# A change to a kernel

A Trainium2 kernel in raw Bass. Each change is traced through the code before it is run; then its result is given, and at the end why.

## The inputs

From the reference program:

~~~python
D_MODEL = 1024
BATCH = 1
SEQ = 512
DEPTH = 1
CHUNK = 64
QBLOCK = 128
SB_HEADS = 8
SB_HEAD_DIM = 64
SB_WIDTH = SB_HEADS * SB_HEAD_DIM
HG_HEADS = 8
HG_KDIM = 64
HG_VDIM = 64
HG_WIDTH = HG_HEADS * HG_KDIM
HG_VWIDTH = HG_HEADS * HG_VDIM
N_BRANCHES = 2
N_GROUPS = 4
EXPERTS_PER_GROUP = 4
N_EXPERTS = N_GROUPS * EXPERTS_PER_GROUP
TOP_K_INNER = 2
D_EXPERT = 512
IN_COLS = 3 * SB_WIDTH + 2 * HG_WIDTH + 2 * HG_VWIDTH + N_BRANCHES * D_MODEL
EPS = 1e-6
MEM_LEN = 256
RET_HEADS = 8
RET_DK = 64
RET_DV = 64
RET_CHUNK = 128
RET_WIDTH = RET_HEADS * RET_DV
RET_THETA_BASE = 10000.0
DIFF_HEADS = 4
DIFF_DQK = 64
DIFF_DV = 2 * DIFF_DQK
DIFF_WIDTH = DIFF_HEADS * DIFF_DV
Q_BLOCK = 128
MIX_WIDTH = RET_WIDTH + DIFF_WIDTH
RET_QK_COLS = RET_HEADS * RET_DK
DIFF_QK_COLS = DIFF_HEADS * 2 * DIFF_DQK
IN_SIZES = (RET_QK_COLS, RET_QK_COLS, RET_WIDTH, RET_WIDTH, DIFF_QK_COLS, DIFF_QK_COLS, DIFF_WIDTH)
XATTN_HEADS = 4
XATTN_DH = D_MODEL // XATTN_HEADS
def setup_inputs(seed=0):
    out = dict(first_inputs(seed))
    for name, value in second_inputs(seed + 1).items():
        if name != "x":
            out[name + "_2"] = value
    return out
def setup_inputs(seed=0):
    import zlib
    import numpy as np
    out = dict(_drawn_inputs(seed))
    spreads = {}
    factors = {'hg_norm_g': 3.816,
     'b_router_group': 3.286,
     'b_router_expert': 4.951,
     'diff_q_gain_2': 5.593,
     'diff_k_gain_2': 4.491,
     'diff_subln_2': 6.119,
     'group_scale_2': 4.301,
     'norm_x_2': 8.0,
     'norm_mem_2': 8.0,
     'xq_gain_2': 8.0,
     'xk_gain_2': 8.0,
     'norm_ffn_2': 13.956}
    for name, (base, spread) in spreads.items():
        noise = np.random.default_rng([zlib.crc32(name.encode()), seed]).standard_normal(out[name].shape)
        drawn = base * np.exp(spread * noise) if base else spread * noise
        out[name] = __import__('jax').numpy.asarray(drawn.astype(out[name].dtype))
    for name, factor in factors.items():
        out[name] = (out[name] * factor).astype(out[name].dtype)
    return out
~~~

## The kernel

This version passes the check below. Parts that the changes do not touch are left out, as marked.

~~~python
from contextlib import ExitStack
import numpy as np
import concourse.bass as bass
from concourse import mybir
F32 = mybir.dt.float32
F32R = mybir.dt.float32r
I32 = mybir.dt.int32
U8 = mybir.dt.uint8
ALU = mybir.AluOpType
ACT = mybir.ActivationFunctionType
AX = mybir.AxisListType.X
P = 128
# ... lines 13 to 16 left out
NE = 16
# ... lines 18 to 32 left out
    def then_inc(self, *_):
        return self
class Counts:
# ... lines 36 to 39 left out
    def mark(self, name, *events, by=1):
        self.n[name] = self.n.get(name, 0) + by
        for e in events:
            assert e not in self.now, e
            self.now[e] = (name, self.n[name])
        return self.sem(name), by
    def at(self, event):
        if event is None or self.known is None:
            return None, 0
        name, value = self.known[event]
# ... lines 50 to 133 left out
    def buf(self, use):
        return self.aps[self.place.get(use, 0) % len(self.aps)]
# ... lines 136 to 158 left out
def staggered(items, width, every=1):
    active, items, turn = [], list(items), 0
    while items or active:
        turn += 1
        if items and len(active) < width and turn % every == 0:
# ... lines 164 to 238 left out
def build(nc, t, force_dense=False):
    ctx = ExitStack()
    with ctx:
        _build(nc, t, ctx, force_dense)
def _build(nc, t, ctx, force_dense):
# ... lines 244 to 249 left out
    at, mark, newest = counts.at, counts.mark, counts.newest
# ... lines 251 to 324 left out
    def plan_slot(w, k0, nk, n0, n, part):
# ... lines 326 to 328 left out
        s.src = w[k0 * P:(k0 + nk) * P, n0:n0 + n].rearrange("(k p) n -> p k n", p=P)
# ... lines 330 to 448 left out
    td3 = tdram.rearrange("(i p) d -> p i d", p=P)
    rt = rest(156, 12)
    rt_at = [0]
    def rtile(*shape):
        n = int(np.prod(shape))
        a = rt[:, rt_at[0]:rt_at[0] + n]
        rt_at[0] += n
        assert rt_at[0] <= 12 * KB
        if len(shape) == 2:
            return a.rearrange("p (a b) -> p a b", b=shape[1])
        if len(shape) == 3:
            return a.rearrange("p (a b c) -> p a b c", b=shape[1], c=shape[2])
        return a
    lg, gm, ge, gs_ = rtile(NT, 20), rtile(NT), rtile(NT, 4), rtile(NT)
    prod, ein, m1, m2 = rtile(NT, 4, 4), rtile(NT, 4), rtile(NT), rtile(NT)
    fg, sel1, sel2 = rtile(NT, 4), rtile(NT, 4), rtile(NT, 4)
    fgw, sel1w, sel2w = rtile(NT), rtile(NT), rtile(NT)
    k1, k2, both, c1 = rtile(NT, 4, 4), rtile(NT, 4, 4), rtile(NT, 16), rtile(NT, 16)
    pb, cm, fl, pp, pf = rtile(NT, 16), rtile(1), rtile(1), rtile(NT, 16), rtile(NT, 2)
    w1, w2 = stat(NT), stat(NT)
    comb = stat(64).rearrange("p (i e) -> p i e", i=NT)
    mem3 = rest(168, 8).rearrange("p (i d) -> p i d", i=2)
    kn = mem3
    mT = [on_k(x[:, :]) for x in (YH, YL)]
    kTm = on_k(rest(120, 8))
    v_m = rest(128, 8).rearrange("p (i d) -> p i d", i=2)
    mscr = ring(split(rest(136, 8), 2) + scratch2,
                [("sq", "nm", 0), ("sq", "nm", 1), ("cp", "nm", 0), ("q", "nm", 0, 0), ("q", "nm", 0, 1),
                 ("cp", "nm", 1), ("q", "nm", 1, 0), ("q", "nm", 1, 1)] + [("hn", f"xk{n}", i) for n in range(2) for i in range(2)])
    NM = ("nm", 2, 2, [mem3[:, i, :] for i in range(2)], mscr, mscr, sc("nmem"), mT, stat(2), stat(2))
    xss = stat(16)
    XG = ring(split(rest(176, 8), 2), [("xg", e) for e in range(NE)])
    XT = [[on_k(XTF[:, (2 * q + n) * 4 * KB:(2 * q + n + 1) * 4 * KB]) for q in range(2)] for n in range(2)]
    AT = [[ATF[:, (2 * q + n) * 2 * KB:(2 * q + n + 1) * 2 * KB] for q in range(2)] for n in range(2)]
    SG = split(rest(184, 4), 2)
    OB = split(R1[:, 0:8 * KB], 2)
    od = odram.rearrange("(s e) d -> s e d", e=NE)
    YB = [rest(136 + 4 * i, 4) for i in range(8)]
    AD = [by4(x) for x in split(rest(136, 16), 2)]
    SGD = by4(rest(152, 8))
    xr = x1
    h2 = hT
    fgb, lamb, lp = rest(168, 4), rest(172, 1), rest(173, 1)[:, 0:128]
    gains = stat(KT)
    scratch3 = ring(split(rest(176, 16), 4), [("q", "n2", *x) for x in rows2])
    spare = split(rest(152, 16), 4)
    row, ss1, r1, ss2_, r2 = (stat(NT) for _ in range(5))
    lsum, dgain = stat(4), stat(4)
    nlam = lsum[:, 3:4]
    mixT = on_k(R1[:, :])
    dqT, dkT, dv, rqT, rkT, rv, rg = (four(k) for k in (104, 112, 136, 144, 152, 160, 168))
    w_small = rest(176, 16)
    wk_mem = split(w_small[:, 0:8 * KB], 4)
    wk = ring(wk_mem, [("hn", x, i) for x in ("dq", "dk") for i in range(NT)])
    wp = ring(split(w_small[:, 8 * KB:16 * KB], 4), [("wp", x, i) for x in ("dq", "dk", "rq", "rk") for i in range(NT)]
              + [(x, p) for p in range(4) for x in ("kz", "rST", "rsq")])
    wkr = ring(wk_mem, [("rw", p, hh) for p in range(4) for hh in range(2)])
    dss, dst_, rss = stat(64), stat(32), stat(32)
    cos, sin = by4(cc("cos")), by4(cc("sin"))
    rot = rest(192, 2)
    g_chunk = const_arrays()[2]
    up = cc("upto").unsqueeze(1).to_broadcast([P, 4, P])
    scratch4 = ring(split(rest(176, 16), 4), [("q", "n3", *x) for x in rows2] + [("sq", "n3", i) for i in range(NT)])
    ssx, rowx, qss = stat(NT), stat(NT), stat(16)
    qTx = on_k(rest(136, 16))
    wxs = ring(split(rest(160, 8), 4), [("wx", n, i) for n in range(2) for i in range(NT)])
    wxq = ring(split(rest(168, 8), 4), [("hn", f"xq{n}", i) for n in range(2) for i in range(NT)])
    wxw = ring(split(rest(104, 16), 8))
    xst = [stat(4) for _ in range(4)]
    oT = [by4(x[:, :]) for x in (OH, OL)]
    PT = [rest(152, 4), rest(156, 4)]
    scratch5 = ring(split(R1[:, 0:8 * KB], 2), norm_order("n4", NT, 2))
    tmp5 = ring(split(R1[:, 8 * KB:16 * KB], 4), [("q", "n4", *x) for x in rows2])
    N4 = ("n4", NT, 2, [xr[:, i, :] for i in range(NT)], scratch5, tmp5, sc("nffn"), h2, stat(NT), stat(NT))
    aT = [x[:, :].rearrange("p (f n) -> p f n", f=FT) for x in (AFH, AFL)]
    sgp = ring(split(R1[:, 0:16 * KB], 8), [("sg", f) for f in range(FT)])
    od3 = t["out"][0].rearrange("(i p) d -> p i d", p=P)
    def halves(src, k0):
        return [x[:, k0:k0 + 4, :] for x in src]
    class Steps:
        def __init__(self):
            self.n = 0
    def tensor(pe):
        def turn(tag, i, src, event, frees=None):
            for half in range(2):
                b, old = banks.use("main", (tag, i, half))
                pe.wait_ge(*at(event))
                pe.wait_ge(*at(old))
                for k in range(4):
                    x = pe.transpose(cols(b, k), cols(src, 4 * half + k), ident)
                ev = [(tag, "t", i, half)]
                if half and frees:
                    ev.append(("free", frees))
                x.then_inc(*mark("pe_turned", *ev))
        def turn4(b, src):
            for c in range(4):
                x = pe.transpose(cols(b, c), cols(src, c), ident)
            return x
        def seg(name, src, ready, way=""):
            c0, nk, nj, feat = SEG[name]
            bs = [banks.use("main", (way + name, j)) for j in range(nj)]
            for k in range(nk):
                c = c0 + k
                hi, lo = chunk(CHH, c), chunk(CHL, c)
                for j in range(nj):
                    b, old = bs[j]
                    if k == 0:
                        pe.wait_ge(*at(old))
                    pe.wait_ge(*at(ready(k, j)))
                    pe.wait_ge(*at((way, "lo", c)))
                    js = slice(j * P, (j + 1) * P)
                    if feat:
                        l, r = (hi[:, js], lo[:, js]), [x[:, k, :] for x in src]
                    else:
                        l, r = [x[:, k, js] for x in src], (hi, lo)
                    pe.matmul(b[:, 0:r[0].shape[1]], l[0], r[0], k == 0, False)
                    pe.matmul(b[:, 0:r[0].shape[1]], l[1], r[0], False, False)
                    m = pe.matmul(b[:, 0:r[0].shape[1]], l[0], r[1], False, k == nk - 1)
                    ev = []
                    if k == nk - 1:
                        ev.append(("full", way + name, j))
                    if j == nj - 1:
                        ev.append((way, "done", c))
                    if ev:
                        m.then_inc(*mark(way + "pe_dense", *ev))
                    yield
        def rows_of(tag):
            return lambda k, j: (tag, "lo", j, 1)
        def all_of(tag, nt=NT):
            return lambda k, j: (tag, "lo", nt - 1, 1)
        pe.wait_ge(*at("ident"))
        for i in range(NT):
            turn("n1", i, scratch1.buf(("cp", "n1", i)), ("n1", "c", i), ("cp", "n1", i))
        drain(seg("q_sb", hT, all_of("n1")))
        drain(seg("k_sb", hT, all_of("n1")))
        drain(seg("v_sb", hT, rows_of("n1")))
        def sb_item(h, i):
            pr, po, nk, dg = h // 2, 64 * (h % 2), (i + 1) * P, slice(i * P, (i + 1) * P)
            z, old = banks.use("zp", ("z", h, i))
            pe.wait_ge(*at(("q_sb", pr)))
            pe.wait_ge(*at(("k_sb", pr)))
            pe.wait_ge(*at(old))
            pe.matmul(z[:, 0:nk], q_sb[po:po + 64, pr, dg], k_sb[po:po + 64, pr, 0:nk], True, True).then_inc(
                *mark("pe_sb", ("sbz", h, i)))
            yield from pause(3 + SB[0] + SB[1])
            b, old = banks.use("tp", ("sbt", h, i))
            pe.wait_ge(*at(("sba", h, i)))
            pe.wait_ge(*at(old))
            a = sbA.buf(("sbA", h, i))
            for j in range(i + 1):
                x = pe.transpose(cols(b, j), cols(a, j), ident)
            x.then_inc(*mark("pe_sb", ("sbt", h, i), ("free", ("sbA", h, i))))
            yield from pause(1 + SB[2])
            d = sbD.buf(("sbD", h, i))
            pe.wait_ge(*at(("sbd", h, i)))
            pe.wait_ge(*at(("v_sb", i)))
            if h > 1:
                pe.wait_ge(*at(("y_sb", h - 2)))
            for j in range(i + 1):
                m = pe.matmul(psum[7][po:po + 64, dg], v_sb[:, j, h * 64:(h + 1) * 64], cols(d, j), j == 0, j == i)
            m.then_inc(*mark("pe_sb", ("sbo", h, i), ("free", ("sbD", h, i))))
        sb_gen = staggered([sb_item(h, i) for h, i in sb_items], SB[3], SB[4])
        w3 = chain(seg("q_hg", hT, all_of("n1")), seg("f_hg", hT, all_of("n1")), seg("v_hg", hT, rows_of("n1")),
                   seg("g_hg", hT, rows_of("n1")), seg("gs0", hT, all_of("n1")))
        interleave(pe.stepping(w3), sb_gen)
        drain(sb_gen)
        ends = Steps()
        def hg_begin(p):
            yield
        def hg_level(p, n):
            yield from pause(HG_LEVEL[0] + 1 + HG_LEVEL[1] if n < 7 else 3)
            if n < 7:
                l = r = KQ.buf(("K", p, n))
            else:
                l, r = k_hg[:, p, :], q_hg[:, p, :]
            for hh in range(2):
                b, old = banks.use("zp", ("hgs", p, n, hh))
# ... lines 626 to 630 left out
                ev = [("hgs", p, n, hh)]
                if hh and n < 7:
                    ev.append(("free", ("K", p, n)))
                m.then_inc(*mark("pe_hg", *ev))
            yield from pause(HG_LEVEL[2] + 1)
        def hg_end(p):
# ... lines 637 to 642 left out
            turn4(b, work.buf(("Kd", p))).then_inc(*mark("pe_hg", ("hgt", p), ("free", ("Kd", p))))
# ... lines 644 to 650 left out
                m = pe.matmul(cols(b, c), cols(kt, c), v_hg[:, c, p * P:(p + 1) * P], True, True)
            m.then_inc(*mark("pe_hg", ("hgu", p), ("free", ("Kt", p))))
            yield from pause(1 + HG_END[2])
            b, old = banks.use("op", ("hgo", p))
            q, s, sp = work.buf(("Q", p)), work.buf(("ST", p)), SCP.buf(("S", p))
            pe.wait_ge(*at(("hgc", p, 7, 1)))
            pe.wait_ge(*at(("hgv", p)))
            pe.wait_ge(*at(("v_hg", 3)))
            pe.wait_ge(*at(old))
            if p == 0:
                pe.wait_ge(*at(("y_sb", 7)))
            for c in range(4):
                if c:
                    pe.matmul(cols(b, c), cols(q, c), cols(s, c - 1), True, False)
                for hh in range(2):
                    m = pe.matmul(b[:, c * P + 64 * hh:c * P + 64 * hh + 64], sp[:, hh * 512 + c * P:hh * 512 + (c + 1) * P],
                                  v_hg[:, c, p * P + 64 * hh:p * P + 64 * hh + 64], c == 0, c == 0 or hh == 1)
            m.then_inc(*mark("pe_hg", ("hgo", p), ("free", ("S", p)), ("free", ("Q", p)), ("free", ("ST", p))))
            yield from pause(3)
            b, old = banks.use("tp", ("hgy", p))
            pe.wait_ge(*at(("hgn", p)))
            pe.wait_ge(*at(old))
            turn4(b, work.buf(("sq", p))).then_inc(*mark("pe_hg", ("hgy", p), ("free", ("sq", p))))
            yield
        hg_gen = staggered(hg_items(hg_begin, hg_level, hg_end), 4, HG_EVERY)
        interleave(seg("gs1", hT, all_of("n1")), hg_gen)
        interleave(chain(seg("gh0", hT, all_of("n1")), seg("gh1", hT, all_of("n1"))), hg_gen)
        def hg_split():
            yield from pause(4)
        def gates_on():
            while ends.n < 4:
                yield
        w3 = chain(gates_on(), *(seg(f"bs{n}", y_sb, lambda k, j: ("y_sb", 2 * k + 1)) for n in range(2)))
        hg_gen = chain(hg_gen, hg_split())
        interleave(pe.stepping(w3), hg_gen)
        pe.flush()
        drain(hg_gen)
        drain(pe.stepping(chain(*(seg(f"bh{n}", y2, lambda k, j: ("y2", k)) for n in range(2)))))
        for n in range(2):
            drain(pe.stepping(seg(f"wo{n}", mgT, lambda k, j: ("mg", k))))
        for i in range(NT):
            turn("tT", i, tn[:, i, :], ("tn", i))
        b, old = banks.use("main", "logits")
        pe.wait_ge(*at(old))
        for name in ("wr", "wr2"):
            pe.wait_ge(*at(name))
        for i in range(NT):
            pe.wait_ge(*at(("tT", "c", i, 1)))
            for k in range(KT):
                m = pe.matmul(b[:, i * 20:(i + 1) * 20], tT[:, k, i * P:(i + 1) * P], wr[:, k, :], k == 0, k == KT - 1)
        m.then_inc(*mark("pe_route", "logits"))
        b, old = banks.use("main", "ranks")
        pe.wait_ge(*at("both"))
        pe.wait_ge(*at(old))
        for i in range(NT):
            for j in range(i + 1):
                pe.matmul(b[:, i * 16:(i + 1) * 16], ones if j < i else cc("before"), both[:, j, :], j == 0, j == i)
        for j in range(NT):
            m = pe.matmul(b[:, 64:80], ones, both[:, j, :], j == 0, j == NT - 1)
        m.then_inc(*mark("pe_route", "ranks"))
        for i in range(2):
            turn("nm", i, mscr.buf(("cp", "nm", i)), ("nm", "c", i), ("cp", "nm", i))
        def k_turn(n, i):
            b, old = banks.use("tp", ("kt", n, i))
            pe.wait_ge(*at((f"xk{n}", "n", i)))
            pe.wait_ge(*at(old))
            turn4(b, kn[:, i, n * 512:(n + 1) * 512]).then_inc(*mark("pe_turned", ("kt", n, i)))
        def seg_turned(name, src, ready, then):
            at_end = SEG[name][1] - 1
            n, nj = 0, SEG[name][2]
            for _ in seg(name, src, ready):
                if n // nj == at_end:
                    pe.postpone(PD[0] + PD[1] + PD[2], lambda j=n % nj: then(j))
                n += 1
                yield
        for n in range(2):
            drain(pe.stepping(seg_turned(f"xk{n}", mT, rows_of("nm"), lambda i, n=n: k_turn(n, i))))
        pe.flush()
        def v_mem(way):
            for n in range(2):
                drain(seg(f"xv{n}", mT, rows_of("nm"), way))
        def sparse():
            def turn_x(e):
                turn("x", e, XG.buf(("xg", e)), ("xg", e), ("xg", e))
            def times(b, pairs, w0, event, *more):
                n = len(pairs)
                for k in range(0, n, 2):
                    w = w0 + k // 2
                    pe.wait_ge(*at(("wlo", w)))
                    hi, lo = wide(0, w), wide(1, w)
                    for q in range(2):
                        l = pairs[k + q]
                        pe.matmul(b, l[0], hi[:, q, :], k + q == 0, False)
                        pe.matmul(b, l[1], hi[:, q, :], False, False)
                        m = pe.matmul(b, l[0], lo[:, q, :], False, k + q == n - 1)
                    ev = [("wdone", w)] + ([event, *more] if k + 2 == n else [])
                    m.then_inc(*mark("pe_expert", *ev))
            turn_x(0)
            w = 0
            for e in range(NE + 1):
                if e < NE:
                    bg, old_g = banks.use("main", ("bg", e))
                    bu, old_u = banks.use("main", ("bu", e))
                    pairs = [[q[:, k, :] for q in XT[e % 2]] for k in range(KT)]
                    pe.wait_ge(*at(("xlo", e, 1)))
                    pe.wait_ge(*at(old_g))
                    times(bg, pairs, w, ("mg", "e", e))
                    pe.wait_ge(*at(old_u))
                    times(bu, pairs, w + 4, ("mu", "e", e))
                    w += 8
                    if e + 1 < NE:
                        turn_x(e + 1)
                if e > 0:
                    s = SG[(e - 1) % 2]
                    b, old = banks.use("tp", ("ta", e - 1))
                    pe.wait_ge(*at(("gu", e - 1)))
                    pe.wait_ge(*at(old))
                    turn4(b, s).then_inc(*mark("pe_turned", ("ta", e - 1)))
                    pairs = [[cols(q, k) for q in AT[(e - 1) % 2]] for k in range(4)]
                    for n in range(2):
                        b, old = banks.use("zp", ("down", e - 1, n))
                        pe.wait_ge(*at(("alo", e - 1)))
                        pe.wait_ge(*at(old))
                        times(b, pairs, w, ("md", e - 1, n))
                        w += 2
            v_mem("sp_")
            pe.wait_ge(*at(("full", "sp_xv1", 1)))
            pe.nop().then_inc(sem("join_pe"), 1)
        def dense():
            s0 = 0
            for e in range(NE + 1):
                if e < NE:
                    for which in range(2):
                        w = moe_slots[s0:s0 + 2]
                        s0 += 2
                        for f in range(4):
                            b, old = banks.use("main", ("dg", e, which, f))
                            pe.wait_ge(*at(old))
                            pe.wait_ge(*at(("tT", "c", NT - 1, 1)))
                            for k in range(KT):
                                pe.wait_ge(sem(f"w_land{w[k // 4].i}"), w[k // 4].landed)
                                m = pe.matmul(b, w[k // 4].ap[:, k % 4, f * P:(f + 1) * P], tT[:, k, :], k == 0, k == KT - 1)
                            m.then_inc(*mark("de_pe", ("dg", e, which, f)))
                if e > 0:
                    a = AD[(e - 1) % 2]
                    for n in range(2):
                        w = moe_slots[s0]
                        s0 += 1
                        pe.wait_ge(sem(f"w_land{w.i}"), w.landed)
                        pe.wait_ge(*at(("da", e - 1, 3)))
                        for i in range(NT):
                            b, old = banks.use("zp", ("dd", e - 1, n, i))
                            pe.wait_ge(*at(old))
                            for f in range(4):
                                m = pe.matmul(b, a[:, f, i * P:(i + 1) * P], w.ap[:, f, :], f == 0, f == 3)
                            m.then_inc(*mark("de_pe", ("dd", e - 1, n, i)))
            v_mem("de_")
            pe.wait_ge(*at(("full", "de_xv1", 1)))
            pe.nop().then_inc(sem("join_pe"), 1)
        state = banks.state()
        def again():
            banks.back_to(state)
        fork(pe, dense, sparse, again)
        banks.holder.clear()
        for i in range(NT):
            turn("n2", i, xr[:, i, :], None)
        def d_turn(x, i):
            b, old = banks.use("tp", ("tp", x, i))
            pe.wait_ge(*at((x, "n", i)))
            pe.wait_ge(*at(old))
            turn4(b, wp.buf(("wp", x, i))).then_inc(*mark("pe_turned", ("tp", x, i), ("free", ("wp", x, i))))
        for x in ("dq", "dk"):
            drain(pe.stepping(seg_turned(x, h2, rows_of("n2"), lambda i, x=x: d_turn(x, i))))
        drain(pe.stepping(seg("dv", h2, rows_of("n2"))))
        pe.flush()
        def df_item(h, i):
            nk, dg = (i + 1) * P, slice(i * P, (i + 1) * P)
            for c in range(2):
                b, old = banks.use("zp", ("dz", h, i, c))
                pe.wait_ge(*at(("dkT", NT - 1)))
                pe.wait_ge(*at(old))
                cs = slice(64 * c, 64 * c + 64)
                pe.matmul(b[:, 0:nk], dqT[cs, h, dg], dkT[cs, h, 0:nk], True, True).then_inc(
                    *mark("pe_df", ("dz", h, i, c)))
            yield from pause(DF[0] + DF[1] + DF[2] + DF[3])
            b, old = banks.use("tp", ("dt", h, i))
            w0 = wk.buf(("E", h, i, 0))
            pe.wait_ge(*at(("dfa", h, i)))
            pe.wait_ge(*at(old))
            for j in range(i + 1):
                x = pe.transpose(cols(b, j), cols(w0, j), ident)
            x.then_inc(*mark("pe_df", ("dt", h, i), ("free", ("E", h, i, 0))))
            yield from pause(DF[4])
            b, old = banks.use("op", ("do", h, i))
            w = wk.buf(("dT", h, i))
            pe.wait_ge(*at(("dfT", h, i)))
            pe.wait_ge(*at(("dv", i)))
            pe.wait_ge(*at(old))
            for j in range(i + 1):
                m = pe.matmul(b[:, 0:P], cols(w, j), dv[:, j, h * P:(h + 1) * P], j == 0, j == i)
            m.then_inc(*mark("pe_df", ("do", h, i), ("free", ("dT", h, i))))
# ... lines 852 to 871 left out
        def rt_item(p):
# ... lines 873 to 913 left out
            turn4(b, wp.buf(("rsq", p))).then_inc(*mark("pe_rt", ("ry", p), ("free", ("rsq", p))))
# ... lines 915 to 919 left out
        for i in range(NT):
            turn("n3", i, xr[:, i, :], ("x3", i, 1))
        def q_turn(n, i):
# ... lines 923 to 925 left out
            turn4(b, wxs.buf(("wx", n, i))).then_inc(*mark("pe_turned", ("qt", n, i), ("free", ("wx", n, i))))
# ... lines 927 to 969 left out
        for i in range(NT):
            turn("n4", i, scratch5.buf(("cp", "n4", i)), ("n4", "c", i), ("cp", "n4", i))
# ... lines 972 to 978 left out
    def scalar(act):
# ... lines 980 to 1004 left out
        def evac_to(name, dst, at_, event, scale=1.0, after=None):
            def evac(j):
                act.wait_ge(*at(("full", name, j)))
                act.wait_ge(*at(after))
                act.copy(dst[:, at_ + j, :], banks.ap((name, j)), scale=scale).then_inc(
                    *mark("act_evac", (event, at_ + j), ("free", (name, j))))
            return evac
        def squares(tag, n, src, ring_, ss, event):
            b = ring_.buf(("sq", tag, n))
            act.wait_ge(*at(event))
            act.wait_ge(*at(ring_.old(("sq", tag, n))))
            act.activation(b, src, ACT.Square, accum=ss[:, n:n + 1]).then_inc(
                *mark("act_norm", (tag, "sq", n), ("free", ("sq", tag, n))))
        def hi_of(tag, i, half, src, dst):
            act.wait_ge(*at((tag, "g", i, half)))
            act.copy(dst[:, 4 * half:4 * half + 4, i * P:(i + 1) * P], by4(src[:, 0:512])).then_inc(
# ... lines 1021 to 1041 left out
        def head_squares(name, i, src, ring_):
# ... lines 1043 to 1045 left out
            act.activation(q[:, 0:512], src, ACT.Square).then_inc(*mark("act_norm", (name, "sq", i)))
        act.dma_start(smalls[:, :], t["smalls"]).then_inc(*mark("d_s", "smalls", by=16))
        act.dma_start(x3[:, 0, :], xd[:, 0, :]).then_inc(*mark("d_x0", ("x", 0), by=16))
        act.dma_start(ident, t["consts"][:, 0:P]).then_inc(*mark("d_id", "ident", by=16))
        for i in range(1, NT):
            act.dma_start(x3[:, i, :], xd[:, i, :]).then_inc(*mark(f"d_x{i}", ("x", i), by=16))
        act.dma_start(consts[:, P:cn], t["consts"][:, P:cn]).then_inc(*mark("d_c", "consts", by=16))
        act.dma_start(masks_f, t["masks"]).then_inc(*mark("d_m", "masks_f", by=16))
# ... lines 1054 to 1096 left out
        for made, event, dst in (("qc", "qh", q_hg), ("gc", "gh", g_hg)):
            for i in range(4):
                act.wait_ge(*at((made, i)))
                act.activation(dst[:, i, :], dst[:, i, :], ACT.Silu).then_inc(*mark("act_hg", (event, i)))
# ... lines 1101 to 1137 left out
        def gates_on():
            while ends.n < 4:
                yield
            for first, made, event, dst in ((0, "gsc", "sigs", sig_s), (2 * KT, "ghc", "sigh", sig_h)):
                for f in range(KT):
                    def sig(made=made, event=event, dst=dst, f=f):
                        act.wait_ge(*at((made, f)))
                        act.activation(dst[:, f, :], dst[:, f, :], ACT.Sigmoid).then_inc(*mark("act_evac", (event, f)))
# ... lines 1146 to 1152 left out
        act.dma_start(xb, xd).then_inc(*mark("d_x2", "xb", by=16))
# ... lines 1154 to 1166 left out
        act.dma_start(g2b, t["ln2_row"].to_broadcast([P, D])).then_inc(*mark("d_g2", "g2b", by=16))
# ... lines 1168 to 1172 left out
        act.dma_start(wr[:, :, 0:4], t["w_router_group"][0].rearrange("(k p) n -> p k n", p=P)).then_inc(*mark("d_wr", "wr", by=16))
        act.dma_start(wr[:, :, 4:20], t["w_router_expert"][0].rearrange("(k p) n -> p k n", p=P)).then_inc(*mark("d_wr2", "wr2", by=16))
        act.dma_start(bias[:, 0:4], t["b_router_group"].to_broadcast([P, 4])).then_inc(*mark("d_br", "br", by=16))
        act.dma_start(bias[:, 4:20], t["b_router_expert"].to_broadcast([P, 16])).then_inc(*mark("d_br2", "br2", by=16))
        for i in range(NT):
            act.wait_ge(*at(("tn", i)))
            act.dma_start(td3[:, i, :], tn[:, i, :]).then_inc(*mark(f"d_t{i}", ("td", i), by=16))
# ... lines 1180 to 1188 left out
        act.dma_start(mem3, t["mem_2"][0].rearrange("(i p) d -> p i d", p=P)).then_inc(*mark("d_mem", "mem", by=16))
# ... lines 1190 to 1202 left out
        def sparse():
# ... lines 1204 to 1223 left out
            for e in range(NE + 1):
                if e < NE:
                    times(w, 4)
                    act.wait_ge(*at(("mg", "e", e)))
                    act.wait_ge(*at(("ta", e - 2) if e > 1 else None))
# ... lines 1229 to 1234 left out
                if e > 0:
                    act.wait_ge(*at(("ta", e - 1)))
                    act.wait_ge(*at(("md", e - 3, 1) if e > 2 else None))
                    act.copy(AT[(e - 1) % 2][0], banks.ap(("ta", e - 1))).then_inc(*mark("sp_act", ("ahi", e - 1)))
# ... lines 1239 to 1247 left out
                    act.dma_start(od[:, e - 1, :], O).then_inc(*mark(f"d_od{e % 2}", ("od", e - 1), by=16))
# ... lines 1249 to 1265 left out
        act.dma_start(fgb, t["final_g"].to_broadcast([P, D])).then_inc(*mark("d_fg", "fgb", by=16))
        act.dma_start(lamb, t["diff_lambda_2"].to_broadcast([P, 256])).then_inc(*mark("d_lam", "lamb", by=16))
# ... lines 1268 to 1341 left out
        def split_to(k, event):
            act.wait_ge(*at(event))
# ... lines 1344 to 1410 left out
    def vector(dve):
# ... lines 1412 to 1462 left out
        def head_norm(name, i, dst, ss, nh, w, ring_, after=None, by=None):
# ... lines 1464 to 1466 left out
            if by is None:
                x = dve.tensor_copy(dst, b)
            else:
                dve.wait_ge(*at(by[1]))
                x = dve.ts(dst, b, by[0], None, ALU.mult)
# ... lines 1472 to 1571 left out
        def hg_end(p):
# ... lines 1573 to 1587 left out
            for c in range(3):
                for hh in range(2):
# ... lines 1590 to 1597 left out
                    ev = [("hgv", p), ("free", ("hgu", p))] if (c, hh) == (2, 1) else []
                    x.then_inc(*mark("dve_hg", ("hgv", p, c, hh), *ev))
# ... lines 1600 to 1680 left out
        def first_of(o, w, src, top):
            own(dve.tt(o, src, over(top), ALU.is_equal))
# ... lines 1683 to 1721 left out
        own(dve.ts(fl, cm, -1.0 if force_dense else float(CAP), None, ALU.is_gt))
# ... lines 1723 to 1728 left out
        def k_turned(n, i):
            b = banks.ap(("kt", n, i))
            dve.wait_ge(*at(("kt", n, i)))
            for hh in range(2):
                ev = [("kt", n, i, "out"), ("free", ("kt", n, i))] + (["kT"] if (n, i) == (1, 1) else [])
# ... lines 1734 to 1736 left out
            x.then_inc(*mark("dve_norm", *ev))
# ... lines 1738 to 1746 left out
        def sparse():
# ... lines 1748 to 1767 left out
            for e in range(NE + 1):
# ... lines 1769 to 1778 left out
                if e > 0:
                    A = AT[(e - 1) % 2]
                    dve.wait_ge(*at(("ahi", e - 1)))
                    dve.tt(A[1], banks.ap(("ta", e - 1)), A[0].bitcast(F32), ALU.subtract).then_inc(
                        *mark("sp_dve", ("alo", e - 1), ("free", ("ta", e - 1))))
# ... lines 1784 to 1797 left out
        def dense():
            def give_back(n, event):
                dve.wait_ge(*at(event))
# ... lines 1801 to 1935 left out
        def rt_item(p):
# ... lines 1937 to 1947 left out
            for c in range(3):
                for hh in range(2):
# ... lines 1950 to 1957 left out
                    ev = [("free", ("ru", p))] if (c, hh) == (2, 1) else []
                    x.then_inc(*mark("dve_rt", ("rst", p, c, hh), *ev))
# ... lines 1960 to 1987 left out
        def add_to_x(name, event, after):
            def evac_of(n):
                def evac(i):
# ... lines 1991 to 1993 left out
                    dve.tt(xs, banks.ap((f"{name}{n}", i)), xs, ALU.add).then_inc(
                        *mark("dve_evac", (event, i, n), ("free", (f"{name}{n}", i))))
# ... lines 1996 to 2091 left out
    def gpsimd(pool):
        def rstd(r, ss, n, count, event, made):
            pool.wait_ge(*at(event))
# ... lines 2095 to 2157 left out
        pool.dma_start(tab[0:2048].rearrange("(s e) o -> s (e o)", e=NE), zer).then_inc(*mark("d_z", "tab0", by=16))
# ... lines 2159 to 2163 left out
        for i in range(NT):
            for c in range(2):
                n = 2 * i + c
                pool.scatter(tab, pos_i[:, n:n + 1], ids_i[:, i:i + 1]).then_inc(*mark(f"d_sc{n}", ("sc", n), by=16))
        for n in range(8):
            pool.wait_ge(*at(("sc", n)))
        pool.dma_start(idx_i[:, :], tab[0:2048].rearrange("(s e) o -> s (e o)", e=NE)).then_inc(*mark("d_idx", "idx", by=16))
        def gather(e):
# ... lines 2172 to 2174 left out
            pool.wait_ge(*at(XG.old(("xg", e))))
            pool.gather(XG.buf(("xg", e)), tdram, idx_i[:, e:e + 1]).then_inc(*mark(f"d_xg{e % 2}", ("xg", e), by=16))
# ... lines 2177 to 2182 left out
        def sparse():
# ... lines 2184 to 2188 left out
            for n in range(8):
                pool.gather(YB[n], odram, pos_i[:, n:n + 1]).then_inc(*mark(f"d_y{n}", ("yg", n), by=16))
            pool.wait_ge(*at(("yg", 7)))
            pool.nop().then_inc(sem("join_pool"), 1)
        def dense():
            pool.wait_ge(*at(("xg", 0)))
            pool.wait_ge(*at(("xg", 1)))
# ... lines 2196 to 2238 left out
    def sync(sp):
        for s in slots:
# ... lines 2241 to 2247 left out
                for i in range(NT):
                    sp.wait_ge(*at(("x", i)))
            sp.dma_start(s.ap, s.src).then_inc(sem(f"w_land{s.i}"), 16)
        for n in range(2):
            for i in range(NT):
                sp.wait_ge(*at(("out", i, n)))
                sp.dma_start(od3[:, i, n * 512:(n + 1) * 512], xr[:, i, n * 512:(n + 1) * 512]).then_inc(
                    *mark(f"d_out{n}{i}", ("stored", i, n), by=16))
        for n in range(2):
            for i in range(NT):
                sp.wait_ge(*at(("stored", i, n)))
    def hg_items(begin, level, end):
        items = []
        for p in range(4):
            items.append(begin(p))
            items += [level(p, n) for n in range(8)]
            items.append(end(p))
        return items
    def fork(eng, dense, sparse, again):
        eng.wait_ge(*at("flag"))
        seen = dict(eng.seen)
        if eng.e is None:
            dense()
            again()
            sparse()
        else:
            flag = eng.e.value_load(flag_i[0:1, 0:1])
            with eng.e.If(flag > 0):
                dense()
            again()
            eng.seen = dict(seen)
            with eng.e.Else():
                sparse()
        eng.seen = seen
        for name in ("pe", "dve", "act", "pool"):
            eng.wait_ge(sem("join_" + name), 1)
    def begin():
        banks.begin()
        for r in rings:
            r.begin()
    begin()
    for program in (tensor, scalar, vector, gpsimd, sync):
        program(Eng(None))
    counts.again()
    begin()
    block = ctx.enter_context(nc.Block())
    @block.tensor
    def _(e):
        tensor(Eng(e))
    @block.scalar
    def _(e):
        scalar(Eng(e))
    @block.vector
    def _(e):
        vector(Eng(e))
    @block.gpsimd
    def _(e):
        gpsimd(Eng(e))
    @block.sync
    def _(e):
        sync(Eng(e))
_WHOLE = ["x", "w_in", "w_branch_sb", "w_branch_hg", "w_out", "w_router_group", "w_router_expert",
          "b_router_group", "b_router_expert", "w_exp_gate", "w_exp_up", "w_exp_down", "mem_2", "w_in_2",
          "w_out_2", "xq_2", "xkv_2", "xo_2", "w_gate_2", "w_up_2", "w_down_2"]
def layout(inputs):
    def col(v, n):
        return np.asarray(v).reshape(n, P).T
    g64 = {k: np.asarray(inputs[k]).reshape(64, 1) for k in ("diff_q_gain_2", "diff_k_gain_2")}
    lbl = np.asarray(inputs["hg_lb_logits"])
    parts = [col(inputs["ln1_g"], 8), col(inputs["ln2_g"], 8), col(inputs["hg_norm_g"], 4), col(lbl[0], 4),
             col(lbl[1], 4), col(inputs["norm_mix_2"], 8), np.concatenate([g64["diff_q_gain_2"]] * 2),
             np.concatenate([g64["diff_k_gain_2"]] * 2), col(inputs["diff_subln_2"], 1),
             col(inputs["group_scale_2"], 8), col(inputs["norm_x_2"], 8), col(inputs["norm_mem_2"], 8),
             col(inputs["xq_gain_2"], 2), col(inputs["xk_gain_2"], 2), col(inputs["norm_ffn_2"], 8),
             col(inputs["final_g"], 8)]
    arrays = {k: np.ascontiguousarray(inputs[k]) for k in _WHOLE}
    arrays["smalls"] = np.ascontiguousarray(np.concatenate(parts, axis=1))
    arrays["ln2_row"] = np.ascontiguousarray(np.asarray(inputs["ln2_g"]).reshape(1, D))
    arrays["final_g"] = np.ascontiguousarray(np.asarray(inputs["final_g"]).reshape(1, D))
    arrays["diff_lambda_2"] = np.ascontiguousarray(np.asarray(inputs["diff_lambda_2"]).reshape(1, 256))
    c, m, _ = const_arrays()
    arrays["consts"], arrays["masks"] = c, m
    return arrays
def make(nc, arrays, force_dense=False):
    t = {k: nc.dram_tensor(f"in_{k}", a.shape, mybir.dt.from_np(a.dtype), kind="ExternalInput").ap()
         for k, a in arrays.items()}
    t["out"] = nc.dram_tensor("out_0_dram", (1, S_LEN, D), F32, kind="ExternalOutput").ap()
    build(nc, t, force_dense)
def kernel(**inputs):
    import concourse.bacc as _bacc
    from concourse.bass_utils import run_bass_kernel_spmd as _run
    nc = _bacc.Bacc("TRN2", target_bir_lowering=False, num_devices=1)
    arrays = layout(inputs)
    make(nc, arrays)
    r = _run(nc, [{f"in_{k}": a for k, a in arrays.items()}], core_ids=[0])
    return r.results[0]["out_0_dram"]
~~~

## The check

Each version is built for the chip and then run in the instruction-level simulator with its race detector on. The run must end, and the outputs must be finite and agree with the reference within bounds. A version can fail by a data race, a semaphore race, a deadlock, NaN or inf, wrong values, a read of memory that it has not written, or a refusal by the build. The simulator fills memory that was never written with NaN and refuses most reads of bytes that still belong to an earlier tile.

## Change 1, to the kernel above

~~~diff
--- before.py
+++ after.py
@@ -529,7 +529,7 @@
         def __init__(self):
             self.n = 0
     def tensor(pe):
-        def turn(tag, i, src, event, frees=None):
+        def turn(tag, i, src, event, frees=None, by="pe_turned"):
             for half in range(2):
                 b, old = banks.use("main", (tag, i, half))
                 pe.wait_ge(*at(event))
@@ -539,7 +539,7 @@
                 ev = [(tag, "t", i, half)]
                 if half and frees:
                     ev.append(("free", frees))
-                x.then_inc(*mark("pe_turned", *ev))
+                x.then_inc(*mark(by, *ev))
         def turn4(b, src):
             for c in range(4):
                 x = pe.transpose(cols(b, c), cols(src, c), ident)
@@ -731,7 +731,7 @@
                 drain(seg(f"xv{n}", mT, rows_of("nm"), way))
         def sparse():
             def turn_x(e):
-                turn("x", e, XG.buf(("xg", e)), ("xg", e), ("xg", e))
+                turn("x", e, XG.buf(("xg", e)), ("xg", e), ("xg", e), "sp_turned")
             def times(b, pairs, w0, event, *more):
                 n = len(pairs)
                 for k in range(0, n, 2):
@@ -765,7 +765,7 @@
                     b, old = banks.use("tp", ("ta", e - 1))
                     pe.wait_ge(*at(("gu", e - 1)))
                     pe.wait_ge(*at(old))
-                    turn4(b, s).then_inc(*mark("pe_turned", ("ta", e - 1)))
+                    turn4(b, s).then_inc(*mark("sp_turned", ("ta", e - 1)))
                     pairs = [[cols(q, k) for q in AT[(e - 1) % 2]] for k in range(4)]
                     for n in range(2):
                         b, old = banks.use("zp", ("down", e - 1, n))
@@ -2338,6 +2338,6 @@
     from concourse.bass_utils import run_bass_kernel_spmd as _run
     nc = _bacc.Bacc("TRN2", target_bir_lowering=False, num_devices=1)
     arrays = layout(inputs)
-    make(nc, arrays)
+    make(nc, arrays, force_dense=True)
     r = _run(nc, [{f"in_{k}": a for k, a in arrays.items()}], core_ids=[0])
     return r.results[0]["out_0_dram"]
~~~

### Trace

1. Hunks in order.
   - `turn` gains `by="pe_turned"`.
   - Its increment becomes `mark(by, *ev)`.
   - `turn_x` passes `"sp_turned"`, touching events `("x","t",e,half)` and `("free",("xg",e))`.
   - The sparse `turn4` of `("ta", e-1)` marks `"sp_turned"`.
   - `make(..., force_dense=True)` changes one DVE constant from CAP to -1.0.
   - No buffer, bank or shape is altered; one semaphore name is new.

2. Flag. `dve.ts(fl, cm, -1.0 if force_dense else float(CAP), None, ALU.is_gt)` compares a maximum of expert counts with -1.0. Counts are never negative, so `fl` is 1 and `eng.e.If(flag > 0)` takes `dense()` on every engine that forks. The conversion into `flag_i` is left out. The operand is an immediate of the same kind as before, so it is legal.

3. Are the counts right when one branch runs but both are traced? `mark` does `self.n[name] = self.n.get(name, 0) + by` at trace time, for dense and then sparse. Any name marked in one branch and waited on after the join needs an equal number of increments in the other.

4. `pe_turned` by hand, from printed PE lines. Before the fork: `n1` 4 x 2 = 8, `tT` 8, `nm` 4, `kt` 4, giving 24. The sparse branch formerly added 16 x 2 for `turn_x` and 16 for `ta`, 48 in all. The first `n2` half was then 73. PE's `dense()` is printed whole and marks only `de_pe` and, through `v_mem("de_")`, `de_pe_dense`. On the dense path the semaphore would stand at 25 where 73 was asked for. With the change, sparse adds nothing to `pe_turned`: first `n2` half 25, last of the eight 32, and each later event follows the hardware count. The new name removes that stall.

5. Do the readers follow the rename? Waits go through events: `act.wait_ge(*at(("ta", e - 1)))`, `XG.old(("xg", e))`, and `at` returns the stored name and value. First trip: x0 gives `sp_turned` 1 and 2. At e=0 x1 gives 3 and 4; at e=1 x2 gives 5 and 6, then `ta` 0 gives 7. The last `ta` 15 gives 48. These waits lie in the sparse branch, which is skipped at run time. The use of `newest` is left out, so a reader by name cannot be excluded there.

6. Other counters of the sparse branch: `pe_expert`, `sp_act`, `sp_dve`, `sp_pe_dense`, `d_od`, `d_y` are private as far as printed. `d_xg0` and `d_xg1` get more marks in sparse, but no printed wait after the join names `xg`. Several lines of the ACT and DVE branches are left out.

7. Could a wait be wrongly skipped after the join? `eng.seen = dict(seen)` precedes the sparse body and `eng.seen = seen` follows it, so neither branch's observations survive. Then each engine waits on the four `join_` semaphores at 1. PE raises its own only after `("full", "de_xv1", 1)`, on a nop that follows a wait for the last matmul. The order is sound for PE.

8. Weights. `sync` does not fork, so its loads must be consumed equally. Dense takes 4 slots for gate and up per e<16 and 2 down per e>0: 64 + 32 = 96. Sparse counts pairs: 8 x 16 + 4 x 16 = 192, two per slot, also 96, in the same order. Slot release is in `give_back`, whose body is mostly left out.

9. Memory on the dense path. `AD` is 136 to 152 KiB and `SGD` 152 to 160. `SGD` covers the start of `rt` at 156; the routing values there precede the fork on DVE, while `comb`, the dense weights by its name, sits in `stat`. The `cp` buffers of `mscr`, which starts at 136, have been turned by PE before the first `dg` matmul. `XG` at 176 could still have gathers 0 and 1 landing when `scratch3` reuses it; `pool.wait_ge(*at(("xg", 0)))` and the same for 1 close that before pool joins.

10. Banks. `again` restores the bank state before sparse, and `banks.holder.clear()` drops old holders, so `turn("n2", ...)` asks for no sparse-only release. The join stands in for it.

11. One more semaphore is allocated. The core has 256 according to the Trainium skill; the total is not printed, but growth is one.

12. Weighing: the one stall visible on the dense path is the one the rename removes, and nothing printed leaves another. The riskiest access is the first `n2` turn and its readers' `pe_turned` wait at 25; `mark(by, *ev)` with `"sp_turned"` closes it. Remaining doubt lies in the unseen parts of the dense branches. Forecast: it passes.

Verdict before the run: it passes the check (chance of passing: 75 in 100).

### Result

The version passed the check.

## Why change 1 passed

A near version deadlocked:

~~~text
DeadlockException: Deadlock detected!
simulate(): machine quiescent with 67 timeline(s) still parked — deadlock:
  core 0 I-12177: parked on SemWait { wait: SyncWait { sync_type: semaphore, id: 158, ant_name: Some("dve_norm"), wait_mode: sem_ge_imm, wait_value: Some(38), wait_reg: None }, receive_overhead_ns: 8 }
  core 0 I-15769: parked on SemWait { wait: SyncWait { sync_type: semaphore, id: 100, ant_name: Some("pe_turned"), wait_mode: sem_ge_imm, wait_value: Some(73), wait_reg: None }, receive_overhead_ns: 7 }
[cut]
~~~

From that version to this one:

~~~diff
--- before.py
+++ after.py
@@ -530,5 +530,5 @@
             self.n = 0
     def tensor(pe):
-        def turn(tag, i, src, event, frees=None):
+        def turn(tag, i, src, event, frees=None, by="pe_turned"):
             for half in range(2):
                 b, old = banks.use("main", (tag, i, half))
@@ -540,5 +540,5 @@
                 if half and frees:
                     ev.append(("free", frees))
-                x.then_inc(*mark("pe_turned", *ev))
+                x.then_inc(*mark(by, *ev))
         def turn4(b, src):
             for c in range(4):
@@ -732,5 +732,5 @@
         def sparse():
             def turn_x(e):
-                turn("x", e, XG.buf(("xg", e)), ("xg", e), ("xg", e))
+                turn("x", e, XG.buf(("xg", e)), ("xg", e), ("xg", e), "sp_turned")
             def times(b, pairs, w0, event, *more):
                 n = len(pairs)
@@ -766,5 +766,5 @@
                     pe.wait_ge(*at(("gu", e - 1)))
                     pe.wait_ge(*at(old))
-                    turn4(b, s).then_inc(*mark("pe_turned", ("ta", e - 1)))
+                    turn4(b, s).then_inc(*mark("sp_turned", ("ta", e - 1)))
                     pairs = [[cols(q, k) for q in AT[(e - 1) % 2]] for k in range(4)]
                     for n in range(2):
@@ -2329,5 +2329,5 @@
     arrays["consts"], arrays["masks"] = c, m
     return arrays
-def make(nc, arrays, force_dense=True):
+def make(nc, arrays, force_dense=False):
     t = {k: nc.dram_tensor(f"in_{k}", a.shape, mybir.dt.from_np(a.dtype), kind="ExternalInput").ap()
          for k, a in arrays.items()}
@@ -2339,5 +2339,5 @@
     nc = _bacc.Bacc("TRN2", target_bir_lowering=False, num_devices=1)
     arrays = layout(inputs)
-    make(nc, arrays)
+    make(nc, arrays, force_dense=True)
     r = _run(nc, [{f"in_{k}": a for k, a in arrays.items()}], core_ids=[0])
     return r.results[0]["out_0_dram"]
~~~

The rule comes from the code. `mark` counts every increment while the program is traced, and `fork` traces `dense()` and then `sparse()`, but only one of them runs. A name waited on after the join must not have its recorded values shifted by the branch that is skipped, whose marks are counted and never run.

Both versions force the dense branch. PE marks `pe_turned` 24 times before the fork: 8 for `n1`, 8 for `tT`, 4 for `nm`, 4 for `kt`. In the near version the skipped sparse branch added 16 x 2 from `turn_x` and 16 from `("ta", e - 1)`, 48 in all. The first `n2` half was therefore recorded as 24 + 48 + 1 = 73, the value in the message: `pe_turned`, wait value 73. The hardware could reach at most 24 plus the first 4 `n2` halves, 28, before it needed those readers. The other wait printed, `dve_norm` at 38, is likely downstream; the rest of the 67 are cut.

Here `mark(by, *ev)` with `"sp_turned"` and `mark("sp_turned", ("ta", e - 1))` keep those 48 apart, so the first `n2` half is 25. In the kernel before change 1 the flag likely selected the sparse branch, where all 48 increments run. That kernel with a dense flag corresponds to the near version.

The trace in hindsight. The forecast was right. Step 4 decided it: its 24, 48, 73 and 25 recount correctly, and the message prints the same 73. The last sentence of step 3 is false for `pe_turned`: `mark` adds the marks of both branches, and PE's `again` restores only the bank state, so equal increments in the other branch would still leave the recorded value above what the hardware reaches. What is needed for `pe_turned` is that the skipped branch adds none, as step 4 then counts it.

Step 5's `sp_turned` values (1 and 2, then 7, last 48) and step 8's 96 slots and 192 pair groups also hold.

Left-out lines carried part of step 2 (how `cm` and `flag_i` are made), step 5 (`newest`), step 6 (ACT and DVE counters), step 8 (`give_back`) and step 9 (where gathers 0 and 1 are issued). The pass settles these for the dense path in the simulator. The sparse path with `sp_turned` is not run, nor is a chip run.

To carry over. When two branches are traced in turn but one runs, count each semaphore that is marked inside a branch and waited on after the join: the skipped branch must not shift its recorded values.
